# A change to a kernel

A Trainium2 kernel in Tile for eight cores. Each change is traced through the code before it is run; then its result is given, and at the end why.

## The inputs

From the reference program:

~~~python
D_MODEL = 1024
BATCH = 1
SEQ = 512
DEPTH = 2
HEAD_DIM = 64
SB_HEADS = 8
SB_WIDTH = SB_HEADS * HEAD_DIM
CONV_CH = 512
CONV_WIDTH = 3
ATT_HEADS = 16
KV_HEADS = 4
GQA_REP = ATT_HEADS // KV_HEADS
ATT_WIDTH = ATT_HEADS * HEAD_DIM
KV_WIDTH = KV_HEADS * HEAD_DIM
IDX_HEADS = 8
IDX_DIM = 64
TOPK_MAX = 256
REL_BUCKETS = 32
REL_MAX_DIST = 128
FFN_HIDDEN = ((-(-8 * D_MODEL // 3) + 255) // 256) * 256
QBLOCK = 128
EPS = 1e-6
N_EVEN = (DEPTH + 1) // 2
N_ODD = DEPTH // 2
EVEN_IN = 3 * SB_WIDTH + 3 * CONV_CH
ODD_IN = ATT_WIDTH + 2 * KV_WIDTH + IDX_HEADS * IDX_DIM + IDX_DIM + IDX_HEADS
kernel_name = "hybrid_stickbreak_shortconv_dsa_block"
_drawn_inputs = setup_float32
def setup_float32(seed: int = 0) -> dict:
    key = jax.random.key(0)
    ks = jax.random.split(key, 14)
    f32 = jnp.float32
    nrm = lambda k, shape, fan_in: jax.random.normal(k, shape, f32) * fan_in ** -0.5
    return {
        'x': jax.random.normal(ks[0], (BATCH, SEQ, D_MODEL), f32),
        'norm_mix': 1.0 + 0.01 * jax.random.normal(ks[1], (DEPTH, D_MODEL), f32),
        'norm_ffn': 1.0 + 0.01 * jax.random.normal(ks[2], (DEPTH, D_MODEL), f32),
        'ev_w_in': nrm(ks[3], (N_EVEN, D_MODEL, EVEN_IN), D_MODEL),
        'ev_conv_w': nrm(ks[4], (N_EVEN, CONV_WIDTH, CONV_CH), CONV_WIDTH),
        'ev_w_out': nrm(ks[5], (N_EVEN, SB_WIDTH + CONV_CH, D_MODEL), SB_WIDTH + CONV_CH),
        'od_w_in': nrm(ks[6], (N_ODD, D_MODEL, ODD_IN), D_MODEL),
        'od_q_gain': 1.0 + 0.01 * jax.random.normal(ks[7], (N_ODD, HEAD_DIM), f32),
        'od_k_gain': 1.0 + 0.01 * jax.random.normal(ks[8], (N_ODD, HEAD_DIM), f32),
        'od_w_out': nrm(ks[9], (N_ODD, ATT_WIDTH, D_MODEL), ATT_WIDTH),
        'rel_bias': 0.5 * jax.random.normal(ks[10], (REL_BUCKETS, ATT_HEADS), f32),
        'ffn_w_gate': nrm(ks[11], (DEPTH, D_MODEL, FFN_HIDDEN), D_MODEL),
        'ffn_w_up': nrm(ks[12], (DEPTH, D_MODEL, FFN_HIDDEN), D_MODEL),
        'ffn_w_down': nrm(ks[13], (DEPTH, FFN_HIDDEN, D_MODEL), FFN_HIDDEN),
    }
def setup_float32(seed=0):
    import zlib
    import numpy as np
    out = dict(_drawn_inputs(seed))
    spreads = {}
    factors = {'norm_mix': 3.191,
     'norm_ffn': 12.887,
     'od_q_gain': 48.44,
     'od_k_gain': 54.881,
     'rel_bias': 8.0}
    for name, (base, spread) in spreads.items():
        noise = np.random.default_rng([zlib.crc32(name.encode()), seed]).standard_normal(out[name].shape)
        drawn = base * np.exp(spread * noise) if base else spread * noise
        out[name] = __import__('jax').numpy.asarray(drawn.astype(out[name].dtype))
    for name, factor in factors.items():
        out[name] = (out[name] * factor).astype(out[name].dtype)
    return out
def setup_inputs():
    return {k: jnp.asarray(v).astype(jnp.bfloat16) for k, v in setup_float32(0).items()}
~~~

## The kernel

This version passes the check below. Parts that the changes do not touch are left out, as marked.

~~~python
import math
import numpy as np
import ml_dtypes
from contextlib import ExitStack
import concourse.bass as bass
from concourse import mybir
AF = mybir.ActivationFunctionType
ALU = mybir.AluOpType
AX = mybir.AxisListType
BF = mybir.dt.bfloat16
F16 = mybir.dt.float16
F32 = mybir.dt.float32
G = [list(range(8))]
CORE = ("core_a", "core_b", "hbm")
NEG = -1.0e30
EPS = 1e-6
ROUNDS = 7
HEADS = [(gp * 8 + r, gp * 8 + 4 + r) for gp in range(2) for r in range(4)]
LNEXP = "natural_log_exp_and_others"
def input_shard_spec():
    return {
        "ev_conv_w": (None, None, CORE),
        "ffn_w_gate": (None, None, CORE),
        "ffn_w_up": (None, None, CORE),
        "ffn_w_down": (None, CORE, None),
    }
def _bucket_of(dist):
    d = np.maximum(dist, 1).astype(np.float32)
    large = 16 + (np.log(d / np.float32(16)) / np.float32(math.log(8.0)) * np.float32(16)).astype(np.int32)
    large = np.minimum(large, 31)
    return np.where(dist < 16, dist, large)
def _consts():
    i = np.arange(128)
# ... lines 34 to 46 stand in the diff
    same = ((i[:, None] % 64) == (i[None, :] % 64)).astype(float)
    lo = -same * (i[:, None] >= 64)
    half = (i // 64)[:, None]
    off = np.zeros((128, ROUNDS, 2))
    st = np.zeros((128, ROUNDS))
    for r in range(ROUNDS):
        off[:, r, 0] = (1 + 2 * half[:, 0]) * 5.0 ** -(r + 1)
        off[:, r, 1] = (2 + 2 * half[:, 0]) * 5.0 ** -(r + 1)
        st[:, r] = 5.0 ** -(r + 1)
    return np.concatenate([same, lo, off.reshape(128, -1), st], 1).astype(np.float32)
def kernel(tc, ins, outs):
    nc = tc.nc
    out = outs[0]
    x = ins["x"]
    ident_d = nc.inline_tensor(np.eye(128).astype(ml_dtypes.bfloat16), name="ident_c")
    cst_d = nc.inline_tensor(_consts(), name="cst")
    cstf_d = nc.inline_tensor(_constsf(), name="cstf")
    q_i = np.arange(512)
    causal_d = nc.inline_tensor(np.where(q_i[None, :] <= q_i[:, None], 0.0, NEG).astype(ml_dtypes.bfloat16), name="causal")
    onehot = np.zeros((32, 512), np.float32)
    onehot[_bucket_of(511 - q_i), q_i] = 1.0
    onehot_d = nc.inline_tensor(onehot.astype(ml_dtypes.bfloat16), name="onehot")
    es = ExitStack()
    with es:
        W = es.enter_context(tc.sbuf_pool(name="w", bufs=1))
        A = es.enter_context(tc.sbuf_pool(name="a", bufs=1))
        P = es.enter_context(tc.psum_pool(name="p", bufs=1))
        D = es.enter_context(tc.tile_pool(name="d", bufs=1, space=bass.MemoryType.DRAM))
        pid = nc.sync.partition_id()
        def ps(tag, shape=None, dt=F32):
            return P.tile(shape or [128, 512], dt, name="ps_" + tag, tag=tag)
        def sb(name, shape, dt=BF, tag=None):
            return A.tile(shape, dt, name=name, tag=tag or name)
        pin = tc.keep_in_program_order
        def pin_pool():
            sends = [i for i in nc.cur_bb.bb.instructions if "RemoteDMA" in type(i).__name__]
            if len(sends) > 1:
                tc.add_manual_dep(sends[-1], sends[-2].name,
                                  mybir.DependencyInfo(mybir.DependencyClass.NoSync, mybir.DependencyReason.DATA), reason="send order")
        def coll(o, i, **kw):
            with tc.collective(replica_groups=G, shared_outs=[o], sems=1) as cc:
                inc = cc.remote_dma_broadcast_einops(o, i, remote_sem=cc.sems[0], **kw)
                cc.wait_inc(cc.sems[0], inc, acquire=[o])
        tc.keep_in_program_order(nc.scalar.preload_act_table_set(LNEXP))
        xn = [A.tile([128, 1024], BF, name=f"xn{i}", tag=f"og{i}") for i in range(4)]
        ident_t = W.tile([128, 128], BF, name="ident")
        nc.scalar.dma_start(out=ident_t[:], in_=ident_d[:, :])
        ident = ident_t[:]
        gsrc = W.tile([32, 128], BF, name="gsrc")
        nc.scalar.dma_start(out=gsrc[0:16, :], in_=ins["norm_mix"].rearrange("l (k p) -> (l k) p", p=128))
        nc.scalar.dma_start(out=gsrc[16:32, :], in_=ins["norm_ffn"].rearrange("l (k p) -> (l k) p", p=128))
        for t in range(4):
            nc.sync.dma_start(out=xn[t][:], in_=x[0, t * 128:(t + 1) * 128, :])
        w0 = W.tile([128, 8, 6, 64], BF, name="w0")
        win = ins["ev_w_in"]
        for slot, sec in ((0, 0), (1, 3), (2, 1), (3, 4), (5, 2), (4, 5)):
# ... lines 103 to 116 stand in the diff
                nc.sync.dma_start(out=wo0[hf * 64:(hf + 1) * 64, 2 * q4:2 * q4 + 2, :],
                                  in_=ins["ev_w_out"][0, hf * 512 + q4 * 128:hf * 512 + (q4 + 1) * 128, :].rearrange("(c p) n -> p c n", p=64))
        wg = W.tile([128, 8, 384], BF, name="wg")
        wu = W.tile([128, 8, 384], BF, name="wu")
        wd = W.tile([128, 3, 1024], BF, name="wd")
        nc.gpsimd.memset(wg[:, :, 352:384], 0.0)
        nc.gpsimd.memset(wu[:, :, 352:384], 0.0)
        nc.gpsimd.memset(wd[96:128, 2, :], 0.0)
        def load_up(l):
            for k in range(4):
                for t_, nm in ((wg, "ffn_w_gate"), (wu, "ffn_w_up")):
                    nc.sync.dma_start(out=t_[:, 2 * k:2 * k + 2, 0:352], in_=ins[nm][l, k * 256:(k + 1) * 256, :].rearrange("(k p) c -> p k c", p=128))
        def load_down(l):
            for k in range(2):
                nc.sync.dma_start(out=wd[:, k, :], in_=ins["ffn_w_down"][l, k * 128:(k + 1) * 128, :])
            nc.sync.dma_start(out=wd[0:96, 2, :], in_=ins["ffn_w_down"][l, 256:352, :])
        load_up(0)
        cstf = W.tile([128, 256 + 3 * ROUNDS], F32, name="cstf")
        cm = W.tile([64, 512], BF, name="cm")
        qkg = W.tile([128, 2], BF, name="qkg")
        rb = W.tile([32, 16], BF, name="rb")
        oh = W.tile([32, 512], BF, name="oh")
        w1v = ins["od_w_in"][0].rearrange("(k p) c -> p k c", p=128)
        w1 = W.tile([128, 8, 2120], BF, name="w1")
        wid = W.tile([128, 8, 2, 64], BF, name="wid")
        gate_d = D.tile([8, 64], BF, name="gate_d")
        def after(n, ap):
            g = nc.sync.dma_start(out=gate_d[n:n + 1, 0:16], in_=ap)
            return tc.issue_after(g.ins)
        epsb = W.tile([128, 1], F32, name="epsb")
        nc.vector.memset(epsb[:], EPS)
        warm = W.tile([128, 512], BF, name="warm")
        nc.vector.memset(warm[:], 0.0)
        def warmup(n, lhsT=None, rhs=None, tag="t1"):
            pw_ = ps(tag)
            for _ in range(n):
                nc.tensor.matmul(pw_[:], lhsT if lhsT is not None else warm[:, 0:128], rhs if rhs is not None else warm[:], start=True, stop=True)
        warmup(14)
# ... lines 155 to 158 left out
        ptb = [ps("z%d" % k, [128, 2, 512], BF) for k in range(4)]
        for t in range(4):
            junk = sb("junk%d" % (t % 2), [128, 1024], BF, tag=("hl", "hr")[t % 2])
            if t % 2 == 0:
                nc.scalar.activation(junk[:], xn[t][:], AF.Square, accum_out=ss[:, t:t + 1])
            else:
                nc.vector.scalar_tensor_tensor(out=junk[:], in0=xn[t][:], scalar=1.0, in1=xn[t][:],
                                               op0=ALU.mult, op1=ALU.mult, accum_out=ss[:, t:t + 1])
            nc.scalar.activation(lnv[:, t:t + 1], ss[:, t:t + 1], AF.Ln, bias=epsb[:], scale=1.0 / 1024)
            nc.scalar.activation(rs[:, t:t + 1], lnv[:, t:t + 1], AF.Exp, scale=-0.5)
            nc.vector.tensor_scalar_mul(xs[t][:], xn[t][:], rs[:, t:t + 1])
            for kt in range(8):
                nc.tensor.transpose(ptb[kt // 2][:, kt % 2, t * 128:(t + 1) * 128], xs[t][:, kt * 128:(kt + 1) * 128], ident)
        tc.keep_in_program_order(nc.scalar.preload_act_table(AF.Softplus))
        gps = ps("t0", [128, 32], BF)
        nc.tensor.transpose(gps[:], gsrc[:], ident[0:32, 0:32])
        gT = W.tile([128, 32], F32, name="gT")
        nc.vector.tensor_copy(gT[:], gps[:])
        xT = A.tile([128, 8, 512], BF, name="xT", tag="xT")
        for kt in range(8):
            if kt % 2 == 0:
                nc.scalar.activation(xT[:, kt, :], ptb[kt // 2][:, kt % 2, :], AF.Copy, scale=gT[:, kt:kt + 1])
            else:
                nc.vector.tensor_scalar_mul(xT[:, kt, :], ptb[kt // 2][:, kt % 2, :], gT[:, kt:kt + 1])
        pA, pB, pC = ps("b0"), ps("b1"), ps("t0")
        for pp, sl, pr in ((pA, slice(0, 2), slice(0, 128)), (pB, slice(2, 4), slice(0, 128))):
            for kt in range(8):
                nc.tensor.matmul(pp[pr, :], w0[:, kt, sl, :], xT[:, kt, :], start=kt == 0, stop=kt == 7)
        AT = A.tile([128, 512], BF, name="AT")
        BT = A.tile([128, 512], BF, name="BT")
        nc.scalar.activation(AT[:], pA[:], AF.Copy)
        nc.vector.tensor_copy(BT[:, 0:256], pB[:, 0:256])
        nc.scalar.activation(BT[:, 256:512], pB[:, 256:512], AF.Copy)
        vS0 = A.tile([128, 4, 64], BF, name="vS0")
        zt, spt = [], []
        for b in range(4):
            n = 512 - 128 * b
            z = ps("z%d" % b, [128, n])
            nc.tensor.matmul(z[:], BT[0:64, b * 128:(b + 1) * 128], AT[0:64, b * 128:512], start=True, stop=False, skip_group_check=True)
            nc.tensor.matmul(z[:, 0:128], ident, cmask, start=False, stop=True, skip_group_check=True)
            s_ = sb("sp%d" % b, [128, n], F16)
            nc.scalar.activation(s_[:], z[:], AF.Softplus, scale=0.125)
            zt.append(z)
            spt.append(s_)
        for kt in range(8):
            nc.tensor.matmul(pC[64:128, :], w0[:, kt, 4, :], xT[:, kt, :], start=kt == 0, stop=kt == 7)
        tc.keep_in_program_order(nc.scalar.preload_act_table_set(LNEXP))
        for b in (3, 2, 1, 0):
            z = zt[b]
            for b2 in range(b, 4):
                off = (b2 - b) * 128
                nc.tensor.matmul(z[:, off:], tri if b2 == b else m8, spt[b2][:], start=False, stop=b2 == 3, skip_group_check=True)
        pV = ps("t1", [128, 4, 64])
        for t in range(4):
            for kt in range(8):
                nc.tensor.matmul(pV[:, t, :], xT[:, kt, t * 128:(t + 1) * 128], w0[:, kt, 5, :], start=kt == 0, stop=kt == 7)
        nc.vector.tensor_copy(vS0[:], pV[:])
        pO = ps("b0", [64, 512])
        for b in range(4):
            n = 512 - 128 * b
            w_ = sb("wt%d" % b, [128, n], BF)
            nc.scalar.activation(w_[:], zt[b][:], AF.Exp, scale=0.125)
            nc.tensor.matmul(pO[:, b * 128:512], vS0[:, b, :], w_[:], start=b == 0, stop=b == 3, skip_group_check=True)
        cat = A.tile([128, 512], BF, name="cat")
        gg = A.tile([128, 512], BF, name="gg")
        yy = A.tile([128, 512], F32, name="yy", tag="sg1")
        cwf = A.tile([128, 3], F32, name="cwf")
        h_ = slice(64, 128)
        nc.vector.tensor_copy(cwf[h_], cw[h_])
        nc.vector.tensor_tensor(out=gg[h_], in0=BT[h_], in1=pC[h_, :], op=ALU.mult)
# ... lines 229 to 237 stand in the diff
        xoT = A.tile([128, 8, 64], BF, name="xoT")
        nc.vector.tensor_copy(xoT[:], pxo[:])
        catR = A.tile([128, 8, 64], BF, name="catR")
        coll(catR[:], cat[:].rearrange("p (s f) -> p s f", s=8), rearrange="R p S f -> S p R f")
# ... lines 242 to 248 stand in the diff
            nc.sync.dma_start(out=rb[:], in_=ins["rel_bias"][:, :])
            nc.sync.dma_start(out=oh[:], in_=onehot_d[:, :])
        warmup(8, lhsT=cat[:, 0:128], tag="t0")
        class Norm:
            def __init__(self, gcol, name):
                self.gcol, self.name = gcol, name
                self.pn = ps("t1", [128, 64])
                self.xg = sb("xg", [128, 8, 64], F32)
                self.sq = sb("sq", [128, 8, 64], BF)
            def feed(self, xt, kts=(0, 8), rows=(0, 64)):
                (a, b), (c, d) = kts, rows
                nc.scalar.activation(self.sq[:, a:b, c:d], xt[:, a:b, c:d], AF.Square)
                for kt in range(a, b):
                    nc.tensor.matmul(self.pn[:, c:d], ones, self.sq[:, kt, c:d], start=kt == 0, stop=kt == 7, skip_group_check=True)
                nc.vector.tensor_tensor(out=self.xg[:, a:b, c:d], in0=xt[:, a:b, c:d],
                                        in1=gT[:, self.gcol + a:self.gcol + b].unsqueeze(2).to_broadcast([128, b - a, d - c]), op=ALU.mult)
            def rstd(self):
                l_ = sb("nl", [128, 64], F32)
                self.r = sb("nr", [128, 64], F32)
                nc.scalar.activation(l_[:], self.pn[:], AF.Ln, bias=epsb[:], scale=1.0 / 1024)
                nc.scalar.activation(self.r[:], l_[:], AF.Exp, scale=-0.5)
            def apply(self, h, kts=(0, 8), rows=(0, 64)):
                (a, b), (c, d) = kts, rows
                nc.vector.tensor_tensor(out=h, in0=self.xg[:, a:b, c:d],
                                        in1=self.r[:, c:d].unsqueeze(1).to_broadcast([128, b - a, d - c]), op=ALU.mult)
        def out_proj(w_, a_, tags, xres, xout, nm):
            for hf in range(2):
                po = ps(tags[hf], [128, 4, 64])
# ... lines 277 to 280 left out
                nc.vector.tensor_tensor(out=xout[:, cs[0]:cs[1], :], in0=po[:], in1=xres[:, cs[0]:cs[1], :], op=ALU.add)
# ... lines 282 to 284 left out
        out_proj(wo0, catR, ("b0", "b1"), xoT, x1, nm)
        RC = ((0, 16), (16, 32), (32, 48), (48, 64))
        NR = len(RC)
        def ffn(l, nm, more, back, fin, sems, outs_):
# ... lines 289 to 291 left out
            for i, (a, b) in enumerate(RC):
# ... lines 293 to 296 left out
            with tc.collective(replica_groups=G, shared_outs=[t[:] for t in halls] + outs_, sems=NR + sems) as cc:
# ... lines 298 to 300 left out
                warmup(6, lhsT=hs[0][:].rearrange("p k f -> p (k f)"), tag="t0")
                more(cc, halls)
                hds = {}
                def front(i):
                    a, b = RC[i]
                    n = b - a
                    pg = ps(("b0", "z0")[i % 2], [128, 3, 8 * n])
                    pu = ps(("b1", "z1")[i % 2], [128, 3, 8 * n])
                    for m in range(3):
                        for pp, w_ in ((pg, wg), (pu, wu)):
                            for kt in range(8):
                                pin(nc.tensor.matmul(pp[:, m, :], w_[:, kt, m * 128:(m + 1) * 128], halls[i][:, :, kt * n:(kt + 1) * n], start=kt == 0, stop=kt == 7))
                    sg = sb("sg%d" % (i % 2), [128, 3, 8 * n], F32)
                    nc.scalar.activation(sg[:], pg[:], AF.Silu)
                    hd = A.tile([128, 3, 8 * n], BF, name=f"hid{l}_{i}", tag=f"hid{i % 2}")
                    nc.vector.tensor_tensor(out=hd[:], in0=pu[:], in1=sg[:], op=ALU.mult)
# ... lines 317 to 326 left out
        recs = [A.tile([128, 8, 8 * (b - a)], BF, name=f"rec0_{i}", tag=f"rec{i}") for i, (a, b) in enumerate(RC)]
        nm1 = []
        eds = []
        def more0(cc, halls):
# ... lines 331 to 333 left out
            ebf = W.tile([16, 1024], BF, name="ebf")
            eps_ = ps("z2", [16, 512])
            nc.tensor.matmul(eps_[:], rb[:], oh[:], start=True, stop=True)
            nc.vector.tensor_copy(ebf[:, 0:512], eps_[:])
            nc.vector.memset(ebf[:, 512:1024], NEG)
            ed = D.tile([16, 1024], BF, name="ed")
            nc.sync.dma_start(out=ed[:], in_=ebf[:])
            eds.append(ed)
        bias = W.tile([128, 8, 512], BF, name="bias")
# ... lines 343 to 352 left out
        def back0(cc, i, a, b, hd):
            n = b - a
            part = A.tile([128, 8, 8, n], BF, name=f"part0_{i}", tag=f"part{i}")
            for hf in range(2):
                pd = ps(("z2", "z3")[hf], [128, 4, 8 * n])
                for c in range(4):
                    ct = 4 * hf + c
                    for m in range(3):
                        pin(nc.tensor.matmul(pd[:, c, :], wd[:, m, ct * 128:(ct + 1) * 128], hd[:, m, :], start=m == 0, stop=m == 2))
                pdv = pd[:].rearrange("p c (s f) -> p s c f", s=8)
                if hf == 0:
                    nc.scalar.activation(part[:, :, 0:4, :], pdv, AF.Copy)
# ... lines 365 to 368 left out
            pin_pool()
# ... lines 370 to 373 left out
        def fin0(cc, i):
# ... lines 375 to 378 left out
            psum = ps("t0", [128, 8, n])
            for s in range(8):
                pin(nc.tensor.matmul(psum[:], ident, recs[i][:, s, :], start=s == 0, stop=s == 7))
            nc.vector.tensor_tensor(out=x2[:, :, a:b], in0=psum[:], in1=x1[:, :, a:b], op=ALU.add)
            nm1[0].feed(x2, rows=(a, b))
        ffn(0, nm, more0, back0, fin0, NR, [t[:] for t in recs])
        nm = nm1[0]
        nm.rstd()
        h1 = A.tile([128, 8, 64], BF, name="h1")
        for hf in range(2):
            nm.apply(h1[:, 4 * hf:4 * hf + 4, :], kts=(4 * hf, 4 * hf + 4))
        pk = ps("z0", [128, 64])
        for kt in range(8):
            nc.tensor.matmul(pk[:], wid[:, kt, :, :], h1[:, kt, :], start=kt == 0, stop=kt == 7)
        kiT = A.tile([128, 64], BF, name="kiT")
        nc.scalar.activation(kiT[:], pk[:], AF.Copy)
        kiA = A.tile([128, 8, 64], BF, name="kiA")
        qi = A.tile([128, 4, 128], BF, name="qi")
        qb = A.tile([128, 8, 128], BF, name="qb")
        nc.gpsimd.memset(qi[:], 0.0)
# ... lines 399 to 405 stand in the diff
        kn = A.tile([128, 128], BF, name="kn")
        vO = A.tile([64, 256], BF, name="vO")
        with tc.collective(replica_groups=G, shared_outs=[kiA[:], kA[:], vD[:]], sems=3) as cc:
            inc = cc.remote_dma_broadcast_einops(kiA[:], kiT[:], remote_sem=cc.sems[0], repeat="R p f -> S p R f")
            cc.wait_inc(cc.sems[0], inc, acquire=[kiA[:]])
            pqi = ps("b0", [128, 4, 64])
            for hp in range(4):
                for kt in range(8):
                    nc.tensor.matmul(pqi[:, hp, :], w1[:, kt, 1536 + hp * 128:1536 + (hp + 1) * 128], h1[:, kt, :], start=kt == 0, stop=kt == 7)
            pw = ps("z1", [128, 8])
            for h2 in range(2):
                for kt in range(8):
                    nc.tensor.matmul(pw[h2 * 64:h2 * 64 + 64, :], h1[:, kt, :], w1[:, kt, 2112:2120], start=kt == 0, stop=kt == 7)
            nc.scalar.activation(qi[0:64, :, 0:64], pqi[0:64], AF.Copy)
            nc.vector.tensor_copy(qi[64:128, :, 64:128], pqi[64:128])
            wsel = A.tile([128, 4], F32, name="wsel")
            sc_ = 1.0 / math.sqrt(64 * 8)
            pwv = pw[:].rearrange("p (a b) -> p a b", b=2)
            nc.vector.tensor_scalar_mul(wsel[0:64, :], pwv[0:64, :, 0], sc_)
            nc.vector.tensor_scalar_mul(wsel[64:128, :], pwv[64:128, :, 1], sc_)
            dwt = A.tile([128, 4, 128], BF, name="dwt")
            dwn = A.tile([128, 4, 128], BF, name="dwn")
            for hp in range(4):
                nc.vector.tensor_scalar_mul(dwn[:, hp, :], pairn, wsel[:, hp:hp + 1])
            for hp in range(4):
                nc.vector.tensor_scalar_mul(dwt[:, hp, :], same, wsel[:, hp:hp + 1])
            psc = ps("b1", [128, 512])
            psn = ps("t1", [128, 512])
# ... lines 434 to 440 stand in the diff
                else:
                    nc.vector.tensor_scalar_max(rl[:], pdt[:], 0.0)
                rls.append(rl)
            for hp in range(4):
                nc.tensor.matmul(psn[:], dwn[:, hp, :], rls[hp][:], start=hp == 0, stop=hp == 3)
# ... lines 446 to 460 stand in the diff
                pss = ps(ptag, [128, n])
                nc.tensor.matmul(pss[:], block, sq_[:, 0:n], start=True, stop=True)
                l_ = sb("hl", [128, 512], F32)
                r_ = sb("hr", [128, 512], F32)
                nc.scalar.activation(l_[:, 0:n], pss[:], AF.Ln, bias=epsb[:], scale=1.0 / 64)
                nc.scalar.activation(r_[:, 0:n], l_[:, 0:n], AF.Exp, scale=-0.5)
                return r_
            with tc.issue_after(last.ins):
                pkk = ps("t0", [128, 128])
                for g in range(2):
                    for kt in range(8):
                        nc.tensor.matmul(pkk[:, g * 64:(g + 1) * 64], w1[:, kt, 1024 + g * 128:1152 + g * 128], h1[:, kt, :], start=kt == 0, stop=kt == 7)
                r_ = head_rstd(pkk, 128, "z0", None)
                nc.vector.scalar_tensor_tensor(out=kn[:], in0=pkk[:], scalar=gq[:, 1:2], in1=r_[:, 0:128], op0=ALU.mult, op1=ALU.mult)
                pv = ps("z1", [64, 256])
                for kt in range(8):
                    nc.tensor.matmul(pv[:], h1[:, kt, :], w1[:, kt, 1280:1536], start=kt == 0, stop=kt == 7)
                nc.scalar.activation(vO[:], pv[:], AF.Copy)
            i0 = cc.remote_dma_broadcast_einops(kA[:], kn[:], remote_sem=cc.sems[1], repeat="R p f -> S p R f")
            i1 = cc.remote_dma_broadcast_einops(vD[:], vO[:], remote_sem=cc.sems[2], repeat="R p f -> S R p f")
            cc.wait_inc(cc.sems[1], i0, acquire=[kA[:]])
            cc.wait_inc(cc.sems[2], i1, acquire=[vD[:]])
            with tc.issue_after(last.ins):
                pq = ps("b0", [128, 512])
                for j in range(8):
                    for h2 in range(2):
                        c0 = HEADS[j][h2] * 64
# ... lines 488 to 504 stand in the diff
                    r0 = HEADS[4 * q4][h2] * 64
                    for q2 in range(2):
                        nc.sync.dma_start(out=wo1[h2 * 64:(h2 + 1) * 64, 4 * q4 + 2 * q2:4 * q4 + 2 * q2 + 2, :],
                                          in_=ins["od_w_out"][0, r0 + q2 * 128:r0 + (q2 + 1) * 128, :].rearrange("(c p) n -> p c n", p=64))
            load_up(1)
            load_down(1)
        rg = A.tile([128, 2], F32, name="rg")
        nc.vector.tensor_copy(rg[:], prg[:])
        offs = A.tile([128, ROUNDS * 3], F32, name="offs")
        nc.vector.tensor_scalar_mul(offs[:], cstf[:, 256:256 + 3 * ROUNDS], rg[:, 0:1])
        base = A.tile([128, ROUNDS + 1], F32, name="base")
        thr = A.tile([128, ROUNDS, 2], F32, name="thr")
        pre = A.tile([128, ROUNDS, 2], F32, name="pre")
        cntd = A.tile([128, ROUNDS], F32, name="cntd")
        cnta = A.tile([128, ROUNDS], F32, name="cnta")
        cnd = A.tile([128, ROUNDS, 2], BF, name="cnd")
        jd = sb("jd", [128, 512], BF, tag="AT")
        ja = sb("ja", [128, 512], BF, tag="BT")
# ... lines 523 to 607 stand in the diff
        x3b = A.tile([128, 8, 64], BF, name="x3b")
        x3r = A.tile([128, 8, 64], BF, name="x3r")
        x3c = A.tile([128, NR, 128], BF, name="x3c")
        recf = [A.tile([128, 8, 128], BF, name=f"recf{i}", tag=f"rec{i}") for i in range(NR)]
        outg = [A.tile([128, 8, 128], BF, name=f"outg{i}", tag=f"og{i}") for i in range(NR)]
# ... lines 613 to 618 stand in the diff
        def back1(cc, i, a, b, hd):
            n = 8 * (b - a)
            part = A.tile([128, 8, 128], BF, name=f"part1_{i}", tag=f"part{i}")
            for hf in range(2):
                pd = ps(("z2", "z3")[hf])
                for m in range(3):
                    pin(nc.tensor.matmul(pd[0:n, :], hd[:, m, :], wd[:, m, hf * 512:(hf + 1) * 512], start=m == 0, stop=m == 2))
                pdv = pd[0:n, :].rearrange("p (s f) -> p s f", s=4)
                if hf == 0:
                    nc.scalar.activation(part[0:n, 0:4, :], pdv, AF.Copy)
                else:
                    nc.vector.tensor_copy(part[0:n, 4:8, :], pdv)
            inc = cc.remote_dma_broadcast_einops(recf[i][0:n], part[0:n], remote_sem=cc.sems[NR + i], rearrange="R p S f -> S p R f")
            cc.wait_inc(cc.sems[NR + i], inc, acquire=[recf[i][0:n]])
            pin_pool()
        def fin1(cc, i):
            a, b = RC[i]
            n = 8 * (b - a)
            pf = ps(("t0", "t1")[i % 2], [128, 128])
            pin(nc.tensor.matmul(pf[0:n, :], x3c[:, i, 0:n], ident, start=True, stop=False))
            for s in range(8):
                pin(nc.tensor.matmul(pf[0:n, :], ident[0:n, 0:n], recf[i][0:n, s, :], start=False, stop=s == 7))
            fo = A.tile([128, 128], BF, name=f"fo{i}")
            nc.vector.tensor_copy(fo[0:n, :], pf[0:n, :])
# ... lines 643 to 648 stand in the diff
~~~

## The check

Each version is built for the chip and then run in the instruction-level simulator with its race detector on. The run must end, and the outputs must be finite and agree with the reference within bounds. A version can fail by a data race, a semaphore race, a deadlock, NaN or inf, wrong values, a read of memory that it has not written, or a refusal by the build. The simulator fills memory that was never written with NaN and refuses most reads of bytes that still belong to an earlier tile. Tile gives a tile its slot at its first write; tiles of one tag take their slots in the order in which the code first writes them, while other ready work may be reordered; a deadlock over slots is found when the kernel is built. The race detector takes semaphore waits and drains, with what follows from them, as order. Queue order serves between TensorE's matmuls and transposes, except in the row-tile case below; on another engine it does not order a compute instruction's write after an earlier compute instruction's read, whatever the distance. It also counts as data races, when nothing orders them, two engines on one PSUM bank and 32-partition quadrant, reads included; two matmuls from different row tiles of one tiling mode into one bank and quadrant; and two Pool instructions in which different Q7 cores both read or both write the same 16 partitions, the cores being counted from each operand's start partition. A wait on an engine's compute instruction covers its earlier compute instructions. Most reads of SBUF or PSUM bytes last written under another tensor's name are refused, padding included.

## Change 1, to the kernel above

~~~diff
--- before.py
+++ after.py
@@ -34,13 +34,17 @@
     same = (i[:, None] % 64) == (i[None, :] % 64)
     block = ((i[:, None] // 64) == (i[None, :] // 64))
     ones = np.ones((128, 128))
-    anti = block * ((i[:, None] % 64) + (i[None, :] % 64) == 63)
+    anti = ((i[:, None] // 16) == (i[None, :] // 16)) * ((i[:, None] % 16) + (i[None, :] % 16) == 15)
     pairT = np.zeros((128, 128))
     pairT[:64] = same[:64]
     tri = -8.0 * (i[:, None] >= i[None, :])
     cmask = np.where(i[:, None] < i[None, :], 0.0, NEG)
     pairn = same * np.where(i[None, :] < 64, 1.0, -1.0)
-    cols = [tri, -8.0 * ones, cmask, ones, block, anti, pairT, same, pairn, NEG * np.eye(128)]
+    sel = np.zeros((128, 4, 8, 16))
+    for c in range(4):
+        for f in range(16):
+            sel[16 * c + f, c, :, f] = NEG
+    cols = [tri, -8.0 * ones, cmask, ones, block, anti, pairT, same, pairn, sel.reshape(128, 512)]
     return np.concatenate(cols, 1).astype(ml_dtypes.bfloat16)
 def _constsf():
     i = np.arange(128)
@@ -103,14 +107,16 @@
             nc.sync.dma_start(
                 out=w0[:, :, slot, :],
                 in_=win[0, :, bass.ds(pid * 64 + sec * 512, 64)].rearrange("(k p) c -> p k c", p=128))
-        C = W.tile([128, 1280], BF, name="C")
+        C = W.tile([128, 1664], BF, name="C")
         nc.sync.dma_start(out=C[:, 0:384], in_=cst_d[:, 0:384])
-        tri, m8, cmask, ones, block, anti, pairT, same, pairn, negI = (C[:, 128 * k:128 * (k + 1)] for k in range(10))
+        tri, m8, cmask, ones, block, anti, pairT, same, pairn = (C[:, 128 * k:128 * (k + 1)] for k in range(9))
+        sel = C[0:64, 1152:1664].rearrange("p (c m) -> p c m", c=4)
         cw = W.tile([128, 3], BF, name="cw")
         nc.sync.dma_start(out=cw[64:128, :], in_=ins["ev_conv_w"][0].rearrange("t c -> c t"))
         xo = A.tile([64, 1024], BF, name="xo")
-        nc.sync.dma_start(out=xo[:], in_=x[0, bass.ds(pid * 64, 64), :])
-        nc.sync.dma_start(out=C[:, 384:1280], in_=cst_d[:, 384:1280])
+        for c in range(4):
+            nc.sync.dma_start(out=xo[16 * c:16 * c + 16, :], in_=x[0, bass.ds(pid * 16 + 128 * c, 16), :])
+        nc.sync.dma_start(out=C[:, 384:1664], in_=cst_d[:, 384:1664])
         wo0 = W.tile([128, 8, 1024], BF, name="wo0", tag="wo")
         for hf in range(2):
             for q4 in range(4):
@@ -229,9 +235,11 @@
         nc.vector.tensor_scalar_mul(yy[h_], gg[h_], cwf[h_, 2:3])
         nc.vector.scalar_tensor_tensor(out=yy[h_, 1:512], in0=gg[h_, 0:511], scalar=cwf[h_, 1:2], in1=yy[h_, 1:512], op0=ALU.mult, op1=ALU.add)
         nc.vector.scalar_tensor_tensor(out=yy[h_, 2:512], in0=gg[h_, 0:510], scalar=cwf[h_, 0:1], in1=yy[h_, 2:512], op0=ALU.mult, op1=ALU.add)
-        nc.vector.tensor_tensor(out=cat[h_], in0=AT[h_], in1=yy[h_], op=ALU.mult)
-        nc.scalar.activation(cat[0:64, 0:256], pO[:, 0:256], AF.Copy)
-        nc.vector.tensor_copy(cat[0:64, 256:512], pO[:, 256:512])
+        own = lambda ap: ap.rearrange("p (c s f) -> p c s f", c=4, s=8)
+        cat4 = cat[:].rearrange("p (s c f) -> p c s f", s=8, c=4)
+        nc.vector.tensor_tensor(out=cat4[h_], in0=own(AT[h_]), in1=own(yy[h_]), op=ALU.mult)
+        nc.scalar.activation(cat4[0:64, 0:2], own(pO[:])[:, 0:2], AF.Copy)
+        nc.vector.tensor_copy(cat4[0:64, 2:4], own(pO[:])[:, 2:4])
         pxo = ps("t0", [128, 8, 64], BF)
         for kt in range(8):
             nc.tensor.transpose(pxo[:, kt, :], xo[:, kt * 128:(kt + 1) * 128], ident[0:64, 0:64])
@@ -242,7 +250,8 @@
         with after(0, catR[0:1, 0, 0:16]):
             load_down(0)
             nc.sync.dma_start(out=cstf[:], in_=cstf_d[:, :])
-            nc.sync.dma_start(out=cm[:], in_=causal_d[bass.ds(pid * 64, 64), :])
+            for c in range(4):
+                nc.sync.dma_start(out=cm[16 * c:16 * c + 16, :], in_=causal_d[bass.ds(pid * 16 + 128 * c, 16), :])
             for hf in range(2):
                 nc.sync.dma_start(out=qkg[hf * 64:(hf + 1) * 64, 0:1], in_=ins["od_q_gain"].rearrange("o d -> d o"))
                 nc.sync.dma_start(out=qkg[hf * 64:(hf + 1) * 64, 1:2], in_=ins["od_k_gain"].rearrange("o d -> d o"))
@@ -399,7 +408,7 @@
         nc.gpsimd.memset(qb[:], 0.0)
         gq = W.tile([128, 2], F32, name="gq")
         nc.vector.tensor_scalar_mul(gq[:, 0:1], qkg[:, 0:1], 0.125)
-        nc.vector.tensor_copy(gq[:, 1:2], qkg[:, 1:2])
+        nc.vector.tensor_tensor(out=gq[:, 1:2], in0=gq[:, 0:1], in1=qkg[:, 1:2], op=ALU.mult)
         kA = A.tile([128, 8, 128], BF, name="kA", tag="xT")
         vD = D.tile([8, 64, 256], BF, name="vD")
         vS = A.tile([128, 4, 256], BF, name="vS")
@@ -434,7 +443,7 @@
             rls = []
             for hp in range(4):
                 pdt = ps("z%d" % hp)
-                dot = nc.tensor.matmul(pdt[:], qi[:, hp, :], kiA[:], start=True, stop=True)
+                dot = nc.tensor.matmul(pdt[:], qi[:, hp, :], kiA[:].rearrange("p r (c f) -> p c r f", c=4), start=True, stop=True)
                 rl = sb("rl%d" % hp, [128, 512], BF)
                 if hp % 2 == 0:
                     nc.scalar.activation(rl[:], pdt[:], AF.Relu)
@@ -446,15 +455,15 @@
             nc.tensor.matmul(psc[:], pairT[0:64, :], cm[:], start=True, stop=False)
             for hp in range(4):
                 last = nc.tensor.matmul(psc[:], dwt[:, hp, :], rls[hp][:], start=False, stop=hp == 3)
-            psc2 = ps("z3", [128, 512])
-            nc.tensor.matmul(psc2[:], pairT[0:64, :], cm[:], start=True, stop=False)
-            for hp in range(4):
-                last = nc.tensor.matmul(psc2[:], dwt[:, hp, :], rls[hp][:], start=False, stop=hp == 3)
             rmx = A.tile([128, 1], F32, name="rmx")
             nc.vector.reduce_max(out=rmx[:], in_=psn[:], axis=AX.X)
             prg = ps("t1", [128, 2])
             nc.tensor.matmul(prg[:, 0:1], cstf[:, 0:128], rmx[:], start=True, stop=True)
-            nc.tensor.matmul(prg[:, 1:2], cstf[:, 128:256], rmx[:], start=True, stop=True)
+            pin(nc.tensor.matmul(prg[:, 1:2], cstf[:, 128:256], rmx[:], start=True, stop=True))
+            psc2 = ps("z3", [128, 512])
+            pin(nc.tensor.matmul(psc2[:], pairT[0:64, :], cm[:], start=True, stop=False))
+            for hp in range(4):
+                last = nc.tensor.matmul(psc2[:], dwt[:, hp, :], rls[hp][:], start=False, stop=hp == 3)
             def head_rstd(pp_, n, ptag, sq_eng):
                 sq_ = sb("hsq", [128, 512], BF)
                 nc.scalar.activation(sq_[:, 0:n], pp_[:], AF.Square)
@@ -488,17 +497,21 @@
                         for kt in range(8):
                             nc.tensor.matmul(pq[h2 * 64:h2 * 64 + 64, j * 64:(j + 1) * 64], w1[:, kt, c0:c0 + 64], h1[:, kt, :], start=kt == 0, stop=kt == 7)
                 r_ = head_rstd(pq, 512, "z2", None)
+                qs = sb("qs", [128, 512], BF)
+                nc.scalar.activation(qs[:], pq[:], AF.Copy)
                 for h2 in range(2):
                     s = slice(h2 * 64, h2 * 64 + 64)
-                    nc.vector.scalar_tensor_tensor(out=qb[s, :, s], in0=pq[s, :].rearrange("p (j f) -> p j f", j=8), scalar=gq[s, 0:1],
-                                                   in1=r_[s, :].rearrange("p (j f) -> p j f", j=8), op0=ALU.mult, op1=ALU.mult)
-        vload = nc.sync.dma_start(out=vS[:], in_=vD[:].rearrange("(t two) p f -> (two p) t f", two=2))
+                    for gp in range(2):
+                        v4 = lambda ap: ap[s, gp * 256:(gp + 1) * 256].rearrange("p (r c f) -> p c r f", r=4, c=4)
+                        nc.gpsimd.tensor_tensor(out=qb[s, gp * 4:gp * 4 + 4, s].rearrange("p c (r f) -> p c r f", r=4), in0=v4(qs), in1=v4(r_), op=ALU.mult)
+        for r in range(8):
+            vload = nc.sync.dma_start(out=vS[16 * r:16 * r + 16, :, :], in_=vD[r].rearrange("(c f) n -> f c n", c=4))
         with tc.issue_after(vload.ins):
             ed = eds[0]
-            for h2 in range(2):
-                for q4 in range(2):
-                    ew = bass.AP(ed[:].tensor, HEADS[4 * q4][h2] * 1024, [[1, 64], [1024, 4], [1, 961]])
-                    nc.sync.dma_start(out=bias[h2 * 64:(h2 + 1) * 64, 4 * q4:4 * q4 + 4, :], in_=ew[:, :, bass.ds(448 - pid * 64, 512)])
+            for gp in range(2):
+                for h in range(8):
+                    ew = bass.AP(ed[:].tensor, (gp * 8 + h) * 1024, [[1, 16], [128, 4], [1, 624]])
+                    nc.sync.dma_start(out=bias[16 * h:16 * h + 16, 4 * gp:4 * gp + 4, :], in_=ew[:, :, bass.ds(112 - pid * 16, 512)])
             wo1 = W.tile([128, 8, 1024], BF, name="wo1", tag="wo")
             for h2 in range(2):
                 for q4 in range(2):
@@ -523,85 +536,111 @@
         nc.vector.tensor_copy(base[:, 0:1], rg[:, 1:2])
         nc.vector.tensor_scalar_add(thr[:, 0, :], offs[:, 0:2], base[:, 0:1])
         stp = lambda r: offs[:, 2 * ROUNDS + r:2 * ROUNDS + r + 1]
-        for r in range(ROUNDS):
-            with tc.high_priority():
+        pnn = ps("t1", [128, ROUNDS])
+        with tc.high_priority():
+            for r in range(ROUNDS):
                 nc.scalar.activation(ja[:], psc2[:], AF.Sign, scale=-1.0, bias=thr[:, r, 1:2], accum_out=cnta[:, r:r + 1])
                 nc.vector.tensor_scalar(out=jd[:], in0=psc[:], scalar1=thr[:, r, 0:1], scalar2=None, op0=ALU.is_ge, op1=ALU.add, accum_out=cntd[:, r:r + 1])
+                pin(nc.vector.tensor_scalar(out=cnd[:, r, 0:1], in0=cntd[:, r:r + 1], scalar1=128.0, scalar2=None, op0=ALU.is_ge))
+                pin(nc.vector.tensor_scalar(out=cnd[:, r, 1:2], in0=cnta[:, r:r + 1], scalar1=256.0, scalar2=None, op0=ALU.is_le))
+                nc.tensor.matmul(pnn[:, r:r + 1], same, cnd[:, r, 0:1], start=True, stop=False, skip_group_check=True)
+                last = nc.tensor.matmul(pnn[:, r:r + 1], same, cnd[:, r, 1:2], start=False, stop=True, skip_group_check=True)
+                if r > 0:
+                    pin(nc.vector.scalar_tensor_tensor(out=base[:, r:r + 1], in0=pnn[:, r - 1:r], scalar=stp(r - 1), in1=base[:, r - 1:r], op0=ALU.mult, op1=ALU.add))
                 if r + 1 < ROUNDS:
-                    nc.vector.tensor_scalar_add(pre[:, r, :], offs[:, 2 * r + 2:2 * r + 4], base[:, r:r + 1])
-                nc.vector.tensor_scalar(out=cnd[:, r, 0:1], in0=cntd[:, r:r + 1], scalar1=128.0, scalar2=None, op0=ALU.is_ge)
-                nc.vector.tensor_scalar(out=cnd[:, r, 1:2], in0=cnta[:, r:r + 1], scalar1=256.0, scalar2=None, op0=ALU.is_le)
-                pnn = ps("t1", [128, 1])
-                nc.tensor.matmul(pnn[:], same, cnd[:, r, 0:1], start=True, stop=False)
-                nc.tensor.matmul(pnn[:], same, cnd[:, r, 1:2], start=False, stop=True)
-                if r + 1 < ROUNDS:
-                    nc.vector.scalar_tensor_tensor(out=thr[:, r + 1, :], in0=pnn[:].to_broadcast([128, 2]), scalar=stp(r), in1=pre[:, r, :], op0=ALU.mult, op1=ALU.add)
-                nc.vector.scalar_tensor_tensor(out=base[:, r + 1:r + 2], in0=pnn[:], scalar=stp(r), in1=base[:, r:r + 1], op0=ALU.mult, op1=ALU.add)
-        lo_ = base[:, ROUNDS:ROUNDS + 1]
-        ul = sb("ul", [128, 512], BF, tag="cat")
-        ee = sb("ee", [128, 512], BF, tag="gg")
-        cu = sb("cu", [128, 512], F32, tag="sg1")
-        vv = sb("vv", [128, 512], BF, tag="catR")
-        m01 = sb("m01", [128, 512], BF)
-        hi_ = A.tile([128, 1], F32, name="hi_")
-        nlt = A.tile([128, 1], F32, name="nlt")
-        need = A.tile([128, 1], F32, name="need")
-        with tc.high_priority():
-            nc.vector.tensor_scalar(out=ul[:], in0=psc[:], scalar1=lo_, scalar2=None, op0=ALU.is_lt, op1=ALU.add, accum_out=nlt[:])
-            nc.vector.tensor_tensor(out=hi_[:], in0=lo_, in1=stp(ROUNDS - 1), op=ALU.add)
-            nc.vector.scalar_tensor_tensor(out=ee[:], in0=psc[:], scalar=hi_[:], in1=ul[:], op0=ALU.is_lt, op1=ALU.subtract)
+                    pin(nc.vector.tensor_scalar_add(pre[:, r, :], offs[:, 2 * r + 2:2 * r + 4], base[:, r:r + 1]))
+                    pin(nc.vector.scalar_tensor_tensor(out=thr[:, r + 1, :], in0=pnn[:, r:r + 1].to_broadcast([128, 2]), scalar=stp(r), in1=pre[:, r, :], op0=ALU.mult, op1=ALU.add))
+                if r >= ROUNDS - 3:
+                    with tc.issue_after(last.ins):
+                        warmup(3, tag="z1")
+            nc.vector.scalar_tensor_tensor(out=base[:, ROUNDS:ROUNDS + 1], in0=pnn[:, ROUNDS - 1:ROUNDS], scalar=stp(ROUNDS - 1), in1=base[:, ROUNDS - 1:ROUNDS], op0=ALU.mult, op1=ALU.add)
+            lo_ = base[:, ROUNDS:ROUNDS + 1]
+            ul = sb("ul", [128, 512], BF, tag="cat")
+            us = sb("us", [128, 512], BF, tag="AT")
+            ee = sb("ee", [128, 512], BF, tag="gg")
+            cu = sb("cu", [128, 512], F16)
+            vv = sb("vv", [128, 512], BF, tag="catR")
+            hi_ = A.tile([128, 1], F32, name="hi_")
+            nlt = A.tile([128, 1], F32, name="nlt")
+            need = A.tile([128, 1], F32, name="need")
+            pin(nc.vector.tensor_tensor(out=hi_[:], in0=lo_, in1=stp(ROUNDS - 1), op=ALU.add))
+            pin(nc.vector.tensor_scalar(out=ul[:], in0=psc[:], scalar1=lo_, scalar2=None, op0=ALU.is_lt, op1=ALU.add, accum_out=nlt[:]))
+            nc.scalar.activation(us[:], psc2[:], AF.Sign, scale=-1.0, bias=hi_[:])
+            nc.vector.scalar_tensor_tensor(out=ee[:], in0=us[:], scalar=0.0, in1=ul[:], op0=ALU.is_gt, op1=ALU.subtract)
             nc.vector.tensor_tensor_scan(out=cu[:], data0=ee[:], data1=warm[:], initial=0.0, op0=ALU.add, op1=ALU.add)
             nc.vector.tensor_scalar(out=need[:], in0=cu[:, 511:512], scalar1=nlt[:], scalar2=-384.0, op0=ALU.add, op1=ALU.add)
             nc.vector.scalar_tensor_tensor(out=vv[:], in0=cu[:], scalar=need[:], in1=ee[:], op0=ALU.is_gt, op1=ALU.mult)
-            nc.vector.tensor_tensor(out=m01[:], in0=ul[:], in1=vv[:], op=ALU.add)
         at = A.tile([128, 8, 64], BF, name="at")
         nmx = A.tile([128, 8], F32, name="nmx")
         sm = A.tile([128, 8], F32, name="sm")
         rv = A.tile([128, 8], F32, name="rv")
-        ZB = ("z0", "z1", "z2", "z3", "t0")
-        pls, prs, pat = {}, {}, None
-        def logits_a(j):
-            pl = ps(ZB[j % 5])
-            g = j // 4
-            nc.tensor.matmul(pl[:], qb[:, j, :], kA[:, :, g * 64:(g + 1) * 64], start=True, stop=False, skip_group_check=True)
-            nc.tensor.matmul(pl[:], anti, bias[:, j, :], start=False, stop=False, skip_group_check=True)
-            pls[j] = pl
-        def soft(j):
-            pl = pls[j]
-            nc.tensor.matmul(pl[:], negI, m01[:], start=False, stop=True, skip_group_check=True)
-            nc.vector.reduce_max(out=nmx[:, j:j + 1], in_=pl[:], axis=AX.X, negate=True)
-            pr = sb("pr%d" % (j % 2), [128, 512], BF)
-            nc.scalar.activation(pr[:], pl[:], AF.Exp, bias=nmx[:, j:j + 1], accum_out=sm[:, j:j + 1])
-            nc.vector.reciprocal(rv[:, j:j + 1], sm[:, j:j + 1])
-            pn_ = sb("pn%d" % (j % 2), [128, 512], BF)
-            nc.gpsimd.tensor_scalar_mul(pn_[:], pr[:], rv[:, j:j + 1])
-            prs[j] = pn_
-        def apply_v(j):
-            pT = ps(("t1", "b1")[j % 2], [128, 4, 128], BF)
-            for kt in range(4):
-                nc.tensor.transpose(pT[:, kt, :], prs[j][:, kt * 128:(kt + 1) * 128], ident)
-            prT = sb("prT%d" % (j % 2), [128, 4, 128], BF)
-            if j % 2 == 1:
+        prn, banks = {}, {}
+        def logits(c, gps_, tag):
+            w = 128 * (c + 1)
+            pl = ps(tag, [128, len(gps_), w])
+            for k, gp in enumerate(gps_):
+                nc.tensor.matmul(pl[:, k, :], qb[:, 4 * gp + c, :], kA[:, :, gp * 64:(gp + 1) * 64].rearrange("p r (c f) -> p c r f", c=4)[:, 0:c + 1],
+                                 start=True, stop=False, skip_group_check=True)
+                nc.tensor.matmul(pl[:, k, :], anti, bias[:, 4 * gp + 3 - c, 0:w], start=False, stop=c == 0, skip_group_check=True)
+            return pl
+        def mask(c, gps_, pl, m, last):
+            for k, gp in enumerate(gps_):
+                nc.tensor.matmul(pl[:, k, :], sel[:, c, :], m[0:64, 0:128 * (c + 1)], start=False, stop=last, skip_group_check=True)
+        def soft(c, gps_, pl):
+            w, n, o = 128 * (c + 1), len(gps_), 2 * c + gps_[0]
+            nc.vector.reduce_max(out=nmx[:, o:o + n], in_=pl[:], axis=AX.X, negate=True)
+            for k, gp in enumerate(gps_):
+                q = o + k
+                pr = sb("pr%d" % (q % 2), [128, 512], BF)
+                nc.scalar.activation(pr[:, 0:w], pl[:, k, :], AF.Exp, bias=nmx[:, q:q + 1], accum_out=sm[:, q:q + 1])
+                nc.vector.reciprocal(rv[:, q:q + 1], sm[:, q:q + 1])
+                pn_ = A.tile([128, w], BF, name=f"pn{q}")
+                nc.vector.tensor_scalar_mul(pn_[:], pr[:, 0:w], rv[:, q:q + 1])
+                prn[q] = pn_
+        def apply_v(c, gp, tag, eng):
+            q, n = 2 * c + gp, c + 1
+            pT = ps(tag, [128, n, 128], BF)
+            for kt in range(n):
+                nc.tensor.transpose(pT[:, kt, :], prn[q][:, kt * 128:(kt + 1) * 128], ident)
+            prT = A.tile([128, n, 128], BF, name=f"prT{q}", tag="prT%d" % (q % 3))
+            if eng:
                 nc.vector.tensor_copy(prT[:], pT[:])
             else:
                 nc.scalar.activation(prT[:], pT[:], AF.Copy)
             for h2 in range(2):
                 s = slice(h2 * 64, h2 * 64 + 64)
-                g = HEADS[j][h2] // 4
-                for kt in range(4):
-                    nc.tensor.matmul(pat[s, j, :], vS[:, kt, g * 64:(g + 1) * 64], prT[:, kt, s], start=kt == 0, stop=kt == 3, skip_group_check=True)
-        for j in range(5):
-            logits_a(j)
+                g = 2 * gp + h2
+                for kt in range(n):
+                    nc.tensor.matmul(pat[s, 4 * gp:4 * gp + 4, 16 * c:16 * c + 16], vS[:, kt, g * 64:(g + 1) * 64], prT[:, kt, s], start=kt == 0, stop=kt == n - 1, skip_group_check=True)
+        l0 = logits(0, (0, 1), "t0")
+        l3 = [logits(3, (0,), "z0"), logits(3, (1,), "z1")]
+        l2 = [logits(2, (0,), "z2"), None]
+        soft(0, (0, 1), l0)
+        l1 = logits(1, (0, 1), "z3")
+        l2[1] = logits(2, (1,), "t0")
+        pre_m = [(3, (0,), l3[0]), (3, (1,), l3[1]), (2, (0,), l2[0]), (2, (1,), l2[1]), (1, (0, 1), l1)]
+        for c, g_, pl in pre_m:
+            mask(c, g_, pl, ul, False)
+        with tc.issue_after(last.ins):
+            warmup(5, tag="b0")
         pat = ps("b0", [128, 8, 64])
-        for j in range(8):
-            soft(j)
-            if j + 5 < 8:
-                logits_a(j + 5)
-            if j > 0:
-                apply_v(j - 1)
-        apply_v(7)
-        nc.vector.tensor_copy(at[:, 0:7, :], pat[:, 0:7, :])
-        nc.vector.tensor_copy(at[:, 7:8, :], pat[:, 7:8, :])
+        for c, g_, pl in pre_m:
+            mask(c, g_, pl, vv, True)
+        soft(3, (0,), l3[0])
+        soft(3, (1,), l3[1])
+        apply_v(3, 0, "t1", 0)
+        soft(2, (0,), l2[0])
+        apply_v(3, 1, "b1", 1)
+        soft(2, (1,), l2[1])
+        apply_v(2, 0, "t1", 0)
+        soft(1, (0, 1), l1)
+        apply_v(2, 1, "b1", 0)
+        apply_v(0, 0, "t1", 1)
+        apply_v(0, 1, "b1", 1)
+        apply_v(1, 0, "t1", 0)
+        apply_v(1, 1, "b1", 1)
+        nc.scalar.activation(at[:, 0:4, :], pat[:, 0:4, :], AF.Copy)
+        nc.vector.tensor_copy(at[:, 4:8, :], pat[:, 4:8, :])
         x3 = A.tile([128, 8, 64], F32, name="x3")
         nm = Norm(24, "h2")
         out_proj(wo1, at, ("z0", "z1"), x2, x3, nm)
@@ -613,6 +652,7 @@
         def more1(cc, halls):
             nc.vector.tensor_copy(x3b[:], x3[:])
             inc = cc.remote_dma_broadcast_einops(x3r[:], x3b[:], remote_sem=cc.sems[3 * NR], rearrange="R p S f -> S p R f")
+            pin_pool()
             cc.wait_inc(cc.sems[3 * NR], inc, acquire=[x3r[:]])
             for i, (a, b) in enumerate(RC):
                 nc.vector.tensor_copy(x3c[:, i, 0:8 * (b - a)].rearrange("p (r f) -> p r f", r=8), x3r[:, :, a:b])
@@ -643,6 +683,5 @@
             inc = cc.remote_dma_broadcast_einops(outg[i][0:n], fo[0:n, :], remote_sem=cc.sems[2 * NR + i], repeat="R p f -> S p R f")
             cc.wait_inc(cc.sems[2 * NR + i], inc, acquire=[outg[i][0:n]])
             pin_pool()
-            for r in range(8):
-                nc.sync.dma_start(out=out[0, r * 64 + a:r * 64 + b, :], in_=outg[i][r * (b - a):(r + 1) * (b - a)].rearrange("p s c -> p (s c)"))
+            nc.sync.dma_start(out=out[0, 8 * a:8 * b, :], in_=outg[i][0:n].rearrange("p s c -> p (s c)"))
         ffn(1, nm, more1, back1, fin1, 2 * NR + 1, [t[:] for t in recf] + [t[:] for t in outg] + [x3r[:]])
~~~

### Trace

1. Hunks in order.
 - Constants: `anti` reverses inside 16-blocks. `negI` gives way to `sel` (64 used rows, 4×128 columns). `C` is [128,1664].
 - `xo` and `cm` load as four 16-row pieces at `pid*16+128*c`. `cat` is written through the permuted view `cat4`.
 - `gq[:,1]` takes both gains. The `kiA` moving operand is permuted.
 - `psc2` (z3) moves behind `prg` (t1).
 - `qs` (new tag) is added, and Pool writes `qb`. `vS` and `bias` use new loads.
 - The search loop keeps one `pnn` [128,7] in t1. `us` takes tag AT, and `cu` is F16 under its own tag.
 - Attention is rewritten per query chunk c, over z0..z3, t0, t1, b0, b1. `m01` is gone.
 - `more1` gains a `pin_pool()`. The output becomes one store per chunk.

2. Token ownership. Rank r holds local index 16c+f, which is position 128c+16r+f. `cat4` sends column (c s f) to slot (s c f), so `catR` rank s receives local (c f). `kiA` viewed as `p c r f` gives natural key order, matching the `cm` columns. The output chunk is i=a/16: `outg[i]` row r*16+f goes to `8*a`+16r+f = 128i+16r+f. These agree.

3. Bias. The loaded element at partition 16h+p, slot k is p+128k+112-16·pid+key. `anti` picks p=15-f, and the slot is k=3-c. The sum is 511-(128c+16pid+f)+key = 511-q+key, as the table wants, and future keys fall at ≥512 where `NEG` is stored. The largest index is 15+384+623=1022, under 1024. This is in bounds.

4. `qb`. `v4` splits the 256 columns into (r c f). The output row is h2*64+16r+f at slot 4gp+c, so row 16h+f is head 8gp+h, matching bias partition 16h+p. The gain of q is dropped from `qb` and multiplied into `gq[:,1]`; `kn` uses that scalar, so the product is kept. Operands are SBUF on Pool: `qs` is written by ScalarE just above, and `r_` by `head_rstd`.

5. Does Pool race with its own memset of `qb`? The memset covers 128 partitions, so cores 4-7 write 64..127. The h2=1 write starts at 64, so cores 0-3 write those partitions. The two overlap in bytes, and it is a write after write on one tile. Tile tracks WAW and emits the semaphores for dependencies it tracks. The four new instructions touch disjoint columns or partitions of each other, and for a given half they use the same cores. No unordered pair is found.

6. `vS[16r+f, c]` comes from `vD[r]` row (c f), so partition index within chunk c is the natural key. All eight loads together write all 128 partitions before `apply_v` reads.

7. Search loop. Round 0: `base[:,0]` is written, `thr[:,0]` is written, counts go to column 0, `pnn[:,0]` closes, `pre[:,0]` uses base 0, and `thr[:,1]` is written. Round 1: `pnn[:,1]` starts, then `base[:,1]` reads `pnn[:,0]`. The start at column 1 clears bits but not data, and column 0 is complete, so its value stands. VectorE reads against PE writes share bank t1; Tile orders same-bank pairs within a tensor. Round 6 writes no `thr`, and `base[:,7]` is formed after the loop. This is sound.

8. Selection tail. `us` is Sign(hi-psc2), so `us>0` means psc2<hi. `psc2` repeats the operands and order of `psc`. `cu` counts at most 512, exact in F16. `us` in tag AT follows `jd`, whose last write is round 6. `sel` column 16h+f takes row 16c+f of `ul[0:64]` with NEG, the right query. Chunk 0 has only 128 keys and k=512-384=128, so it needs no mask.

9. PSUM slots. t0: `l0`, read by `soft(0)`, then `l2[1]`. z3: `psc2`, last read by `us`, then `l1`. b1: `psc`, last read by `ul`, then `pT`. t1: `pnn`, then `pT`. b0: `pq`, warmup, `pat`. Each successor is written after its predecessor's readers in code order, so no cycle appears. Sizes: two×128, two×256, 384 and 512 fp32 each fit in 2 KiB.

10. Groups inside one bank. Do two groups stay open together? In `logits` each k runs `start=True` and then `anti` with `start=False`. For `logits(1, (0, 1), "z3")`, `pl` is [128,2,256], one whole bank.
 - k=0: the start matmul clears the bank and sets columns 0..255. `anti` adds, and its `stop` is `c == 0`, false. The group stays open.
 - k=1: `start=True` on columns 256..511, all four quadrants. As the Trainium skill's PSUM page says, this clears the written bits of the whole 2 KiB bank over the quadrants written, not only its own columns. Columns 0..255 keep their data with bits clear.
 - `mask(1, (0,1), l1, ul, False)`, k=0: `start=False` onto clear bits, so it overwrites. The content becomes NEG·ul, and q·k plus bias is lost.
 - `mask(..., vv, True)`, k=0: bits are set now, so it adds NEG·vv.
 `skip_group_check=True` leaves no group check on this.

11. Other uses of the pattern. `l0` also holds two groups, but k=0 is complete before k=1 starts and no mask follows, so its data is intact. `l2` and `l3` hold one gp per bank. `pat` closes each group over kt before the next group of that quadrant. For `l1` no line reseeds k=0, and PE order is program order, so the clear always precedes the mask.

12. Effect. For gp=0, c=1, `soft` sees 0 at kept keys and about -1e30 elsewhere. The maximum is 0, the exponentials are 1 or 0, and the sum is 128. All is finite. The weights become uniform over kept keys instead of a softmax of logits sharpened by gains near 48 and 55 and a bias of factor 8. That covers heads 0..7 on positions 128..255, and it passes through `out_proj` into the residual and the scaled FFN norm.

13. Space. Growth is 768 (`C`), 1024 (`qs`), 1024 (`cu`), 3072 (`pn`), 1024 (`prT`), less 1024 (`m01`), about 6 KiB. Some tile declarations are left out, so a total cannot be formed. The large printed tiles (`w1` 33920 B, `wo` 16384 B, FFN weights 18432 B) suggest room.

14. New views have three free dimensions (`cat4`, `v4`), within the 4-D tensor layout. The DVE two-input operations keep both inputs on one start partition: `AT[h_]` and `yy[h_]` at 64, `us` and `ul` at 0.

15. Weighing. The only fault found is the second `start=True` in bank z3 while the k=0 group is still open. It is certain on every schedule and gives finite wrong logits. What could spare it is a simulator that clears only the written columns, but written-bits are followed. The forecast is wrong values.

Verdict before the run: it gives wrong values (chance of passing: 21 in 100).

### Result

The version passed the check.

## Why change 1 passed

A near version was refused by the build:

~~~text
ValueError: I-1321 (InstTensorTensor): ins[0], tensor 'ps_b0_1182', is in PSUM, which the Pool engine (nc.gpsimd) cannot read or write, and the compiler refuses it. Issue this instruction on nc.vector or nc.scalar, or give it a tensor in SBUF
~~~

From that version to this one:

~~~diff
--- before.py
+++ after.py
@@ -498,10 +498,11 @@
                             nc.tensor.matmul(pq[h2 * 64:h2 * 64 + 64, j * 64:(j + 1) * 64], w1[:, kt, c0:c0 + 64], h1[:, kt, :], start=kt == 0, stop=kt == 7)
                 r_ = head_rstd(pq, 512, "z2", None)
+                qs = sb("qs", [128, 512], BF)
+                nc.scalar.activation(qs[:], pq[:], AF.Copy)
                 for h2 in range(2):
                     s = slice(h2 * 64, h2 * 64 + 64)
-                    eng = (nc.vector, nc.gpsimd)[h2]
                     for gp in range(2):
                         v4 = lambda ap: ap[s, gp * 256:(gp + 1) * 256].rearrange("p (r c f) -> p c r f", r=4, c=4)
-                        eng.tensor_tensor(out=qb[s, gp * 4:gp * 4 + 4, s].rearrange("p c (r f) -> p c r f", r=4), in0=v4(pq), in1=v4(r_), op=ALU.mult)
+                        nc.gpsimd.tensor_tensor(out=qb[s, gp * 4:gp * 4 + 4, s].rearrange("p c (r f) -> p c r f", r=4), in0=v4(qs), in1=v4(r_), op=ALU.mult)
         for r in range(8):
             vload = nc.sync.dma_start(out=vS[16 * r:16 * r + 16, :, :], in_=vD[r].rearrange("(c f) n -> f c n", c=4))
~~~

The near version gave half of its `qb` products to `nc.gpsimd` with `in0=v4(pq)`, and `pq` is the PSUM tile `ps("b0", [128, 512])`. The message names that operand, `ps_b0_1182`, in I-1321. The rule is in the message and also on the Trainium skill's PSUM page: Pool can neither read nor write PSUM.

The passing version closes this with `nc.scalar.activation(qs[:], pq[:], AF.Copy)`. ScalarE can read PSUM, and the four Pool multiplies then take only SBUF: `qs`, `r_` and `qb`. The copy precedes them, and Tile supplies the wait. It also rounds q to BF16 before the multiply.

The next risk on these lines is the h2=1 write of `qb`. It starts at partition 64, while `memset(qb[:], 0.0)` starts at 0, so different Q7 cores write the same partitions. That is a tracked WAW on one tile, and the run reported no race.

One risk is not closed by any printed line. In `l1` the k=1 `start=True` falls in z3 while k=0 still awaits its masks. By the PSUM page it clears k=0's bits. The pass shows no failing effect; the reason is not determined. The simulator may clear less than the page states, or the bounds may absorb the loss. On a chip: not run.

The trace in hindsight. Step 10 carried the forecast, and steps 12 and 15 turned it into "certain on every schedule". It quoted `start=True` and `skip_group_check=True` for `l1` and applied the chip's measured zero region, the 2 KiB bank over the quadrants written. The recount holds: 2×256 fp32 fill the bank, and the masks use `start=False`.

What went unchecked was that the simulator clears bits over that same region, and that the loss would exceed the check's bounds. Step 15 named the first doubt and dismissed it with "written-bits are followed", which does not give the extent of a clear. No printed code settles either point, so the confidence was too high. Step 11's "PE order is program order" claimed too much as a general rule: ready work may be reordered. For `l1`, one tile in one bank, code order makes the clear before the mask certain. The result and the trace's forecast disagree; the pass does not withdraw the chip concern.

Step 4 did reach the place where the near version broke, noting "Operands are SBUF on Pool". Step 15 should have ranked it among the risks. The terms of step 13 add up to 5888 bytes, but its `prT` term is wrong. The third tag, `prT2`, holds only q=2 and q=5, at most 3×128 BF16 or 768 bytes, so `prT` grows by 768 rather than 1024 and the sum is 5632 bytes. The conclusion of that step does not change.

To carry over. When elementwise work moves to Pool, trace every operand to its pool and require an SBUF copy of any PSUM source. Where two open accumulation groups share a bank and quadrant, report the chip hazard separately from the simulator forecast.
